# A change to a kernel

A Trainium2 kernel in raw Bass. Each change is traced through the code before it is run; then its result is given, and at the end why.

## The inputs

From the reference program:

~~~python
D_MODEL = 2048
BATCH = 1
SEQ = 512
DEPTH = 1
DEC_BATCH = 8
DEC_SEQ = 8
PAST_LEN = 256
PAGE_SIZE = 128
MIX_WIDTH = D_MODEL
FOX_WIDTH = MIX_WIDTH // 2
FOX_HEAD_DIM = 128
FOX_HEADS = FOX_WIDTH // FOX_HEAD_DIM
FOX_SCALE = FOX_HEAD_DIM ** -0.5
Q_BLOCK = 128
FORGET_BIAS_INIT = 3.0
SSM_WIDTH = MIX_WIDTH - FOX_WIDTH
SSM_CH_PER_GROUP = 16
SSM_GROUPS = SSM_WIDTH // SSM_CH_PER_GROUP
SSM_STATE = 64
IN_SPLITS = (FOX_WIDTH, 2 * FOX_WIDTH, 3 * FOX_WIDTH, 3 * FOX_WIDTH + FOX_HEADS)
IN_WIDTH = 3 * FOX_WIDTH + FOX_HEADS + SSM_WIDTH
PEER_HEADS = 8
PEER_N_KEYS = 128
PEER_N_EXPERTS = PEER_N_KEYS * PEER_N_KEYS
PEER_TOPK = 16
PEER_KEY_DIM = 256
PEER_HALF = PEER_KEY_DIM // 2
PEER_BLOCK = 128
N_MOD = 6
EPS = 1e-6
kernel_name = "hymba_fox_s5_peer_adaln_step"
~~~

The reference program's inputs, by name, type and shape:

~~~text
x_prompt: float32 [1, 512, 2048]
x_sample: float32 [8, 8, 2048]
cache_k: float32 [1, 20, 128, 8, 128]
cache_v: float32 [1, 20, 128, 8, 128]
cache_logf: float32 [1, 20, 128, 8]
state_ssm_re: float32 [1, 8, 64, 64]
state_ssm_im: float32 [1, 8, 64, 64]
page_table: int32 [8, 2]
c_prompt: float32 [1, 2048]
c_sample: float32 [8, 2048]
w_ada: float32 [1, 2048, 12288]
b_ada: float32 [1, 12288]
g_norm1: float32 [1, 2048]
g_norm2: float32 [1, 2048]
w_in: float32 [1, 2048, 4104]
b_forget: float32 [1, 8]
ssm_a_re: float32 [1, 64, 64]
ssm_a_im: float32 [1, 64, 64]
ssm_log_dt: float32 [1, 64]
ssm_b_re: float32 [1, 64, 64, 16]
ssm_b_im: float32 [1, 64, 64, 16]
ssm_c_re: float32 [1, 64, 16, 64]
ssm_c_im: float32 [1, 64, 16, 64]
ssm_d: float32 [1, 1024]
w_glu: float32 [1, 1024, 1024]
b_glu: float32 [1, 1024]
g_attn_out: float32 [1, 1024]
g_ssm_out: float32 [1, 1024]
w_out: float32 [1, 2048, 2048]
peer_w_q: float32 [1, 2048, 2048]
peer_subkeys: float32 [1, 8, 2, 128, 128]
peer_u: float32 [1, 16384, 2048]
peer_v: float32 [1, 16384, 2048]
g_final: float32 [2048]
~~~

## The kernel

This version passes the check below. Parts that the changes do not touch are left out, as marked.

~~~python
import math
from contextlib import ExitStack
import concourse.bass as bass
import concourse.mybir as mybir
from concourse.alu_op_type import AluOpType as ALU
F32 = mybir.dt.float32
F32R = mybir.dt.float32r
BF16 = mybir.dt.bfloat16
I32 = mybir.dt.int32
U32 = mybir.dt.uint32
ACT = mybir.ActivationFunctionType
AX = mybir.AxisListType.X
P = 128
D = 2048
KC = D // P
NPR = 512
DB, DS = 8, 8
NSM = DB * DS
T = NPR + NSM
# ... lines 20 to 23 left out
H = 8
# ... lines 25 to 29 left out
G, NST, CG = 64, 64, 16
# ... lines 31 to 34 left out
GB = P // CG
NGB = G // GB
PH, NK, TK = 8, 128, 16
EPS = 1e-6
NEG = -1e30
# ... lines 40 to 49 stand in the diff
FAR = NMOD // JB - NEAR
EB = 8
NSB = NK // EB
class Chain:
    def __init__(self, eng, sem):
        self.eng, self.sem, self.n, self.base = eng, sem, 0, 0
    def __call__(self, ins):
        ins.then_inc(self.sem, 1)
        self.n += 1
        self.eng.wait_ge(self.sem, self.base + self.n)
    def mark(self, ins):
        ins.then_inc(self.sem, 1)
        self.n += 1
# ... lines 63 to 86 left out
def modulate(nc, I, O, S, C, sem):
    ctx = ExitStack()
    sb = lambda n, s, d=F32: ctx.enter_context(nc.sbuf_tensor(n, s, d))
    ps = lambda n, s, d=F32: ctx.enter_context(nc.psum_tensor(n, s, d))
    NBLK = NEAR
    NR = 4
    with ctx:
        x, mod = sb("x", [P, KC, T]), S["mod"]
        h_hi, h_lo = S["h_hi"], S["h_lo"]
# ... lines 96 to 105 left out
        ps_norm = ps("ps_norm", [P, 2, 512])
# ... lines 107 to 163 left out
        def _(pe):
            pe.wait_ge(silu_done, 1)
            def rows(n):
                if n >= 2:
                    pe.wait_ge(row_copied, n - 1)
                for f in range(2):
                    i = 2 * n + f
                    pe.wait_ge(w_full[i % NR], 16 * (i // NR + 1))
                    for k in range(KC // 2):
                        g, part = k % CT, f * (KC // 2) + k
# ... lines 174 to 198 left out
        def _(dve):
# ... lines 200 to 208 left out
            for c in range(KC):
                ins = dve.tensor_tensor(x[:, c, :], x[:, c, :], rstd[:], ALU.mult)
# ... lines 211 to 229 left out
def project_inputs(nc, I, O, S, C, sem):
    ctx = ExitStack()
    sb = lambda n, s, d=F32: ctx.enter_context(nc.sbuf_tensor(n, s, d))
    ps = lambda n, s, d=F32: ctx.enter_context(nc.psum_tensor(n, s, d))
    with ctx:
        h_hi, h_lo, qkvu, logf = S["h_hi"], S["h_lo"], S["qkvu"], S["logf"]
# ... lines 236 to 242 left out
        mod, c_cols, pick, b_ada = S["mod"], S["c_cols"], S["pick"], S["b_ada"]
# ... lines 244 to 251 left out
        ps_out = [ps(f"ps_proj{q}", [P, 2, 512]) for q in range(2)]
# ... lines 253 to 334 left out
        def _(pe):
            def far_rows(j, e):
                for f in range(2):
                    pe.wait_ge(ada_full[f], 32 * FB * j + 16 * (e + 1))
                    for k in range(KC // CT):
                        part = (2 * (e % 2) + f) * CT + k
# ... lines 341 to 463 left out
def attend_prompt(nc, I, O, S, C, sem):
    ctx = ExitStack()
    sb = lambda n, s, d=F32: ctx.enter_context(nc.sbuf_tensor(n, s, d))
    ps = lambda n, s, d=F32: ctx.enter_context(nc.psum_tensor(n, s, d))
    NQ = NPR // P
    with ctx:
# ... lines 470 to 472 left out
        sel = sb("sel_neg_p", [H, H, P])
# ... lines 474 to 484 left out
        ps_s = [ps(f"ps_s{j}", [P, 512]) for j in range(NQ)]
# ... lines 486 to 666 left out
    sb = lambda n, s, d=F32: ctx.enter_context(nc.sbuf_tensor(n, s, d))
    ps = lambda n, s, d=F32: ctx.enter_context(nc.psum_tensor(n, s, d))
# ... lines 669 to 697 left out
        ps_s = ps("ps_s_s", [P, 512])
        ps_t = ps("ps_t_s", [P, 512])
# ... lines 700 to 942 left out
def s5_layer(nc, I, O, S, C, sem):
# ... lines 944 to 958 left out
    with outer:
# ... lines 960 to 965 left out
        sb = lambda n, s, d=F32: ctx.enter_context(nc.sbuf_tensor(n, s, d))
        ps = lambda n, s, d=F32: ctx.enter_context(nc.psum_tensor(n, s, d))
        with ctx:
# ... lines 969 to 1054 left out
            def _(pe):
                ident = C["ident"]
# ... lines 1057 to 1110 left out
                def step(ins):
                    chain(ins)
                    pool.sem_inc(held, 1)
# ... lines 1114 to 1129 left out
            def _(dve):
# ... lines 1131 to 1211 left out
                        dve.scalar_tensor_tensor(m_rows[:, g, :], C["ident"][:], d_col[:, bass.ds(GB * cb + g, 1)],
                                                 m_raw[:, g, :], ALU.mult, ALU.add).then_inc(m_copied, 1)
                def copy_ends(cb):
                    for x, (bank, done) in enumerate(((ps_b, hs_done), (ps_e, ht_done))):
                        dve.wait_ge(done, cb + 1)
                        for r in range(2):
                            ins = dve.tensor_copy(local[:, :, x, bass.ds(GB * cb + 4 * r, 4)].rearrange("p k g -> p g k"),
# ... lines 1219 to 1232 left out
        sb = lambda n, s, d=F32: ctx.enter_context(nc.sbuf_tensor(n, s, d))
        ps = lambda n, s, d=F32: ctx.enter_context(nc.psum_tensor(n, s, d))
        with ctx:
# ... lines 1236 to 1248 left out
            gate = [sb(f"glu_gate{u}", [P, T]) for u in range(2)]
# ... lines 1250 to 1357 left out
            def _(dve):
# ... lines 1359 to 1401 left out
                def copy_z(cb):
                    dve.wait_ge(z_turned, cb + 1)
                    for r in range(2):
                        ins = dve.tensor_copy(
                            u_all[:, bass.ds(cb, 1), :].rearrange("p c (k t) -> p t (c k)", t=LC)[:, 4 * r:4 * r + 4],
                            ps_z[:, r, 0:4 * CK].rearrange("p (t k) -> p t k", t=4))
                    ins.then_inc(z_copied, 1)
# ... lines 1409 to 1418 left out
                for n in range(NGB):
                    dve.wait_ge(glu_gated, n + 1)
                    dve.tensor_tensor(ssm[:, n, :], u_all[:, n, :], gate[n % 2][:], ALU.mult).then_inc(glu_done, 1)
def merge_and_query(nc, I, O, S, C, sem):
    ctx = ExitStack()
    sb = lambda n, s, d=F32: ctx.enter_context(nc.sbuf_tensor(n, s, d))
    ps = lambda n, s, d=F32: ctx.enter_context(nc.psum_tensor(n, s, d))
    with ctx:
        mod, h_hi, h_lo = S["mod"], S["h_hi"], S["h_lo"]
# ... lines 1428 to 1435 left out
        gated = sb("gated", [P, NSM])
        ident = sb("ident_m", [P, P])
# ... lines 1438 to 1443 stand in the diff
        def carve(n):
            at[0] += n
            return spare[:, at[0] - n:at[0]]
        keys = carve(HX * NK).rearrange("p (x n) -> p x n", x=HX)
        s_sel = carve(NTT * NK).rearrange("p (i n) -> p i n", i=NTT)
        val = carve(NTT * HX * TK).rearrange("p (i x t) -> p i x t", i=NTT, x=HX)
        idx_f = carve(NTT * HX * TK).rearrange("p (i x t) -> p i x t", i=NTT, x=HX)
        val_c = carve(NTT * TK).rearrange("p (i t) -> p i t", i=NTT)
        idx_c = carve(NTT * TK).bitcast(U32).rearrange("p (i t) -> p i t", i=NTT)
        ps_norm = ps("ps_norm2", [P, 2, 512])
        ps_out = [ps(f"ps_out{q}", [P, 2, 512]) for q in range(2)]
        ps_s = ps("ps_sc", [P, 2, 512])
# ... lines 1456 to 1460 left out
        scale_done, xn_done, h_prompt, h_sample, x_out = (
            sem(n) for n in ("scale2_done", "xn2_done", "h2_prompt", "h2_sample", "x1_out"))
        h_hi_done, h_lo_done = sem("h2_hi_done"), sem("h2_lo_done")
# ... lines 1464 to 1469 stand in the diff
        block = ctx.enter_context(nc.Block())
        @block.sync
        def _(sp):
# ... lines 1473 to 1489 left out
            sp.dma_start(S["x1_dram"].rearrange("(k p) t -> p k t", p=P), x[:]).then_inc(x_out, 16)
            sp.wait_ge(x_out, 16)
            sp.wait_ge(xn_done, KC)
            sp.dma_start(keys.rearrange("p x n -> p (x n)"), I["subkeysT"]).then_inc(keys_in, 16)
# ... lines 1494 to 1505 stand in the diff
                act.wait_ge(mix_in, 32)
                for c in range(H):
                    n = part * H + c
# ... lines 1509 to 1511 left out
                act.wait_ge(sq_used, H * (part + 1))
# ... lines 1513 to 1516 left out
            def high_parts(i, u):
                act.wait_ge(w_full[u], 16 * i + 16)
                act.wait_ge(out_done[u], i)
                act.activation(w_hi[u][:], raw[u][:], ACT.Copy).then_inc(hi_done[u], 1)
            high_parts(0, 0)
            high_parts(0, 1)
            for c in range(KC):
                act.wait_ge(mixed, c + 1)
                act.activation(h_hi[:, c, :], h[:, c, :], ACT.Copy).then_inc(m_hi_done, 1)
# ... lines 1526 to 1537 left out
            for c in range(KC):
                act.wait_ge(xn_done, c + 1)
                act.activation(h[:, c, 0:NPR], h[:, c, 0:NPR], ACT.Identity, scale=scale2[:, c, 0:1],
                               bias=mod[:, 3 * KC + c, 0:1]).then_inc(h_prompt, 1)
            act.wait_ge(h_prompt, KC)
# ... lines 1543 to 1548 stand in the diff
            def copy_scores(c):
                act.wait_ge(s_done, c + 1)
                act.wait_ge(s_free, c + 1)
                act.activation(s_sel[:, 0:4, :].rearrange("p i n -> p (i n)"), ps_s[:, 0, :], ACT.Copy
                               ).then_inc(s_copied, 1)
                act.activation(s_sel[:, 4, :], ps_s[:, 1, 0:NK], ACT.Copy).then_inc(s_copied, 1)
            act.wait_ge(x_out, 16)
# ... lines 1556 to 1565 left out
        def _(pe):
# ... lines 1567 to 1573 left out
            def project(first, parts_done):
                with pe.Fori(0, NW) as i:
                    for u in range(2):
                        pe.wait_ge(lo_done[u], i + first + 1)
                        pe.wait_ge(out_read[u], i + first)
# ... lines 1579 to 1588 left out
            pe.wait_ge(std_done, 2)
# ... lines 1590 to 1602 stand in the diff
                    pe.wait_ge(s_copied, 4 * i + 2 * u)
                c = 2 * i + u
                key = keys[:, bass.ds(c, 1), :].rearrange("p c n -> p (c n)") if not isinstance(c, int) else keys[:, c, :]
                for n in range(NTT):
                    mm = pe.matmul(ps_s[:, n // 4, (n % 4) * NK:(n % 4 + 1) * NK], q_st[u][:, COLS[n]:COLS[n] + P], key,
                                   start=True, stop=True)
                mm.then_inc(s_done, 1)
            def queries(i, first):
# ... lines 1611 to 1616 stand in the diff
                        mm = product(pe, ps_out[u], [((w_hi[u][:, k, :], w_lo[u][:, k, :]),
                                                      (h_hi[:, k, :], h_lo[:, k, :]))], k == 0, k == KC - 1)
                        if k == 4:
                            if u == 1:
                                scores(i, 0, first)
                            elif not first:
# ... lines 1623 to 1632 left out
        def _(pool):
            pool.memset(ident[:], 0.0).then_inc(ident_clear, 1)
            pool.wait_ge(ident_clear, 1)
            pool.affine_select(out=ident[:], in_=ident[:], compare_op=ALU.not_equal, fill=1.0,
                               base=0, pattern=[[-1, P]], channel_multiplier=1).then_inc(ident_ready, 1)
        @block.vector
        def _(dve):
# ... lines 1640 to 1661 left out
            with dve.Fori(0, NW) as i:
                step.loop(i, 6)
                for q in range(2):
                    dve.wait_ge(out_done[q], i + 1)
                    c = bass.ds(2 * i + q, 1)
                    gate = mod[:, bass.ds(2 * KC + 2 * i + q, 1), :].rearrange("p c r -> p (c r)")
# ... lines 1668 to 1695 left out
            def copy_out(i):
                dve.wait_ge(out_done[0], NW + i + 1)
                dve.tensor_copy(halves(q_st[0][:]), fold(ps_out[0])).then_inc(out_read[0], 1)
            def copy_tokens(part):
                dve.wait_ge(tok_turned, part + 1)
                dve.tensor_copy(h_tok[:, 2 * part:2 * part + 2, :], ps_norm[:]).then_inc(tok_copied, 1)
            def search(c):
# ... lines 1703 to 1715 left out
                dve.tensor_copy(val[:, :, at_c, :].rearrange("p i c t -> p i (c t)"), val_c[:]).then_inc(s_free, 1)
                dve.tensor_copy(idx_f[:, :, at_c, :].rearrange("p i c t -> p i (c t)"), idx_c[:]).then_inc(found, 1)
            dve.wait_ge(x_out, 16)
# ... lines 1719 to 1728 left out
            copy_out(NW - 1)
# ... lines 1730 to 1741 stand in the diff
    k = 2 if a <= s < b else 1
    return [n + j for j in range(k) if 0 <= n + j < NTURN]
def item_of(n):
    a, b = DOUBLE
    m = n + FIRST
    return m if m < a else a + (m - a) // 2 if m < 2 * b - a else m - (b - a)
def parts_of(s):
    found = []
    for i, at in enumerate(FIRST_PARTS):
# ... lines 1751 to 1762 stand in the diff
    ps = lambda n, s, d=F32: ctx.enter_context(nc.psum_tensor(n, s, d))
# ... lines 1764 to 1766 left out
    NG = 3
    PREP = ((), (), (0,), (1,), (2, 3), (4,), (5, 6), (7,))
    HX = 2 * PH
    Q = NQ_
    BT = TB // Q
    PK = PH * TK
    with ctx:
# ... lines 1774 to 1787 stand in the diff
            def carve(n):
# ... lines 1789 to 1792 left out
        of_at = carver(at[:].rearrange("p b t -> p (b t)"))
        of_gates = carver(gates[:].rearrange("p b j t -> p (b j t)"))
# ... lines 1795 to 1817 stand in the diff
        ps_t = ps_v[0]
# ... lines 1819 to 1821 left out
        at_in, gates_in, gated = sem("at_in"), sem("gates_in"), sem("gated")
        w_hi_done, w_lo_done = sem("w_hi_done"), sem("w_lo_done")
# ... lines 1824 to 1830 stand in the diff
        far, far_sq, rows_done, cols_done, g_sum, g_free = (
            sem(n) for n in ("far", "far_sq", "rows_done", "cols_done", "g_sum", "g_free"))
        g_out = [sem(f"g_out{x}") for x in range(2)]
        ident_clear, ident_ready = sem("ident_e_clear"), sem("ident_e_ready")
# ... lines 1835 to 1838 left out
        def _(sp):
            def load(n):
                if n >= 2:
                    sp.wait_ge(lo_done, n - 1)
                src = I["uT"][n] if n < NK else I["vT"][n - NK]
                sp.dma_start(raw[n % 2][:], src).then_inc(raw_in[n % 2], 16)
# ... lines 1845 to 1851 left out
            def load_a(g):
# ... lines 1853 to 1855 left out
                sp.wait_ge(hits_used, NTT)
                if g:
                    sp.wait_ge(w_lo_done, EB * g)
                sp.dma_start(at[:], S["a_dram"][g * EB:(g + 1) * EB].rearrange("b p t -> p b t")).then_inc(at_in, 16)
# ... lines 1860 to 1882 stand in the diff
            store_a(NK - 1)
            load_a(1)
            load_gates(1)
            for r in range(NK - 2):
                load(NK + r + 2)
# ... lines 1888 to 1890 left out
            for n in range(2):
# ... lines 1892 to 1903 stand in the diff
                pool.tensor_tensor(hit[1], hit[1], bc(idx_of(i)[:, 1:HX:2, :], 2, [P, PH, TK, TK]), ALU.mult
                                   ).then_inc(hits_done, 1)
            def find_far(n):
# ... lines 1907 to 1909 left out
                at_n = slice(Q * n, Q * n + Q)
                pool.tensor_tensor(hot[n % 2], bc(sel[:, 0, at_n], 2, [P, Q, P]), bc(count, 1, [P, Q, P]), ALU.subtract
                                   ).then_inc(far, 1)
            pool.memset(ident, 0.0).then_inc(ident_clear, 1)
# ... lines 1914 to 1920 stand in the diff
                        weigh_hits(i)
                for n in turns_of(s + 1):
# ... lines 1923 to 1938 stand in the diff
            def wait_used(n):
                if n <= NK:
                    act.wait_ge(used, n)
                else:
                    act.wait_ge(chunk_done, CV * (n - NK))
            def split(n):
# ... lines 1945 to 1947 left out
                act.activation(hi[n % 2], raw[n % 2][:].rearrange("p (k c) -> p k c", k=KC), ACT.Copy).then_inc(hi_done, 1)
            def gelu(s):
# ... lines 1950 to 1952 left out
                act.activation(wt[s % 2][:], ps_u[s % 2][:, 0:ND], ACT.Gelu_apprx_tanh).then_inc(a_done, 1)
# ... lines 1954 to 1956 left out
            def copy_turned(i):
                act.wait_ge(t_done, i)
                act.activation(sel[:, :, P * (i - 1):P * i], ps_t[:, 0:3 * P].rearrange("p (n t) -> p n t", n=3),
                               ACT.Copy).then_inc(t_copied, 1)
            def copy_gates(n):
# ... lines 1962 to 1966 left out
                act.activation(out[k % 2][:, :, t:t + Q].rearrange("p j t -> p t j"),
                               ps_g[n % 2][:].rearrange("p (t j) -> p t j", t=Q), ACT.Copy).then_inc(g_free, 1)
# ... lines 1969 to 1971 left out
            def one_hot(n):
                act.wait_ge(far_sq, n + 1)
                act.activation(hot[n % 2], hot[n % 2], ACT.Relu, scale=-1.0, bias=1.0).then_inc(rows_done, 1)
            def split_w(g, b):
                act.wait_ge(gated, g * EB + b + 1)
                wait_used(NK + QV * (g - 1) if g else NK)
                act.activation(slot(h_hi, (g % 2) * EB + b), at[:, b, :], ACT.Copy).then_inc(w_hi_done, 1)
            act.sem_inc(g_free, 2)
            split(0)
            for s in range(NK):
                split(s + 1)
                if s:
                    gelu(s - 1)
# ... lines 1985 to 1991 stand in the diff
                    copy_gates(n)
# ... lines 1993 to 1995 left out
                    one_hot(n)
# ... lines 1997 to 2003 stand in the diff
                    split(NK + r + 1)
# ... lines 2005 to 2009 left out
        def _(pe):
# ... lines 2011 to 2020 left out
            def turn_tops(i):
                pe.wait_ge(ident_ready, 1)
                pe.wait_ge(res_part, 2 * i + 2)
                pe.wait_ge(hits_used, i + 1)
# ... lines 2025 to 2031 stand in the diff
                pe.wait_ge(cols_done, Q * n + Q)
# ... lines 2033 to 2036 left out
            def items(lo_s, hi_s, turns):
                with pe.Fori(lo_s // 2, hi_s // 2) as i:
                    for u in range(2):
                        item_u(2 * i + u, u)
                        for n, par in turns(i, u):
                            spread(n, par)
            def unit_v(r, u, g, q, par, skip):
                pe.wait_ge(lo_done, r + NK + 1)
# ... lines 2045 to 2059 left out
            one = lambda i, u: [(2 * i + (u - FIRST), u)]
# ... lines 2061 to 2064 left out
            items(2, TURNED[0], none)
            turn_tops(1)
            items(TURNED[0], FIRST, none)
            items(FIRST, TURNED[1], one)
# ... lines 2069 to 2076 stand in the diff
            items(last, NK, none)
            for q in range(QV):
# ... lines 2079 to 2086 left out
        def _(dve):
            step = Chain(dve, v_step)
            def split(n):
                dve.wait_ge(hi_done, n + 1)
                dve.tensor_tensor(lo[n % 2], raw[n % 2][:].rearrange("p (k c) -> p k c", k=KC), hi[n % 2].bitcast(F32),
                                  ALU.subtract).then_inc(lo_done, 1)
# ... lines 2093 to 2098 stand in the diff
                elif part <= 5:
                    for x in range(PH):
                        if part == 1:
                            step.mark(dve.max(top[:, x, 0:8], cand[:, x, :]))
                        elif part == 2:
                            step.mark(dve.max_index(pos[:, x, 0:8], top[:, x, 0:8], cand[:, x, :]))
# ... lines 2105 to 2112 left out
                elif part == 6:
# ... lines 2114 to 2119 left out
                    dve.tensor_tensor(diff, top, top[:, :, 0:1].broadcast_to([P, PH, TK]), ALU.subtract).then_inc(top_done, 1)
# ... lines 2121 to 2127 left out
                elif part == 8:
                    dve.tensor_reduce(res[0], hit[0], AX, ALU.add).then_inc(res_part, 1)
# ... lines 2130 to 2132 left out
                    dve.tensor_tensor(res[2], diff, bc(tot[:], 2, [P, PH, TK]), ALU.mult).then_inc(res_part, 1)
                else:
                    dve.wait_ge(hits_done, i + 1)
                    dve.tensor_reduce(res[1], hit[1], AX, ALU.add).then_inc(hits_used, 1)
# ... lines 2137 to 2145 stand in the diff
                    dve.wait_ge(g_sum, n - 1)
                for j in range(Q):
# ... lines 2148 to 2165 stand in the diff
                    dve.wait_ge(at_in, 16 * (g + 1))
                    dve.wait_ge(gates_in, 16 * (g + 1))
                w = at[:, b, :].rearrange("p (b t) -> p b t", t=TB)
                dve.tensor_tensor(w, w, gates[:, :, b, :], ALU.mult).then_inc(gated, 1)
            def split_w(g, b):
                dve.wait_ge(w_hi_done, g * EB + b + 1)
                dve.tensor_tensor(slot(h_lo, (g % 2) * EB + b), at[:, b, :], slot(h_hi, (g % 2) * EB + b).bitcast(F32),
                                  ALU.subtract).then_inc(w_lo_done, 1)
            def add(r, c):
                n, b = CV * r + c, CV * (r % QV) + c
                dve.wait_ge(chunk_done, n + 1)
                if r >= QV:
# ... lines 2178 to 2189 stand in the diff
                    weigh_columns(n)
            for b in range(EB):
                gate(0, b)
# ... lines 2193 to 2195 left out
            dve.tensor_tensor(tok_w[:], tok_w[:], e_gate[:], ALU.mult).then_inc(tok_gated, 1)
            dve.wait_ge(tok_gated, 1)
            dve.wait_ge(acc_clear, 1)
            for r in range(NK):
# ... lines 2200 to 2203 left out
                for b in blocks:
                    gate(g, b)
                if r + 1 < NK:
                    split(NK + r + 1)
# ... lines 2208 to 2222 stand in the diff
        ident = sb("ident_f", [P, P])
# ... lines 2224 to 2229 stand in the diff
        ident_clear, ident_ready, turned = sem("ident_f_clear"), sem("ident_f_ready"), sem("tok_turned_f")
        v_step = sem("fin_v_step")
# ... lines 2232 to 2244 left out
        def _(pool):
            pool.memset(ident[:], 0.0).then_inc(ident_clear, 1)
# ... lines 2247 to 2252 stand in the diff
                act.wait_ge(added, c + 1)
                if c >= 2:
                    act.wait_ge(sq_used, c - 1)
                act.activation(sq[c % 2][:], x[:, c, :], ACT.Square).then_inc(sq_done, 1)
            act.wait_ge(sq_used, KC)
            act.activation(halves(std[:]), fold(ps_norm), ACT.Sqrt, scale=1.0 / D, bias=C["eps"][:, 0:1]
# ... lines 2259 to 2267 stand in the diff
                pe.wait_ge(sq_done, c + 1)
                for a in range(2):
                    mm = pe.matmul(ps_norm[:, a, 0:HT], C["ones"][:], sq[c % 2][:, a * HT:(a + 1) * HT],
# ... lines 2271 to 2273 left out
        def _(dve):
            step = Chain(dve, v_step)
            gate = mod[:, 5 * KC:6 * KC, :]
            for n in range(4):
                c4 = slice(4 * n, 4 * n + 4)
                dve.wait_ge(x_in[n], 16)
                dve.wait_ge(turned, n + 1)
# ... lines 2281 to 2290 stand in the diff
            dve.wait_ge(g_in, 16)
            dve.wait_ge(added, KC)
# ... lines 2293 to 2296 left out
def set_constants(nc, I, O, S, C, sem):
    ready = sem(f"{C["ident"].name}_ready")
    with nc.Block() as block:
        @block.gpsimd
        def _(pool):
            pool.memset(C["eps"][:], EPS).then_inc(ready, 1)
            pool.memset(C["ones"][:], 1.0).then_inc(ready, 1)
            pool.memset(C["ident"][:], 0.0).then_inc(ready, 1)
# ... lines 2305 to 2310 left out
    def sem(name):
        used.append(nc.alloc_semaphore(name=name))
        return used[-1]
# ... lines 2314 to 2316 left out
def build(nc, I, O):
    tile = lambda n, s: nc.sbuf_tensor(n, s, F32)
    scratch = lambda n, s: nc.dram_tensor(n, s, F32).ap()
# ... lines 2320 to 2326 stand in the diff
        with tile("ident_a", [P, P]) as C["ident"], tile("qkvu", [P, 4 * H, T]) as S["qkvu"], \
                tile("logf", [H, T]) as S["logf"]:
            stage(nc, set_constants, *args)
            with nc.sbuf_tensor("h_hi", [P, KC, T], F32R) as S["h_hi"], \
                    nc.sbuf_tensor("h_lo", [P, KC, T], F32R) as S["h_lo"], \
# ... lines 2332 to 2337 left out
                stage(nc, attend_sample, *args)
# ... lines 2339 to 2347 stand in the diff
    import numpy as np
    f = {n: np.asarray(a) for n, a in inputs.items()}
    cols = lambda v, n: np.ascontiguousarray(v.reshape(n, P).T)
    a = {}
    a["xT"] = np.concatenate([f["x_prompt"].reshape(NPR, D), f["x_sample"].reshape(NSM, D)]).T
# ... lines 2353 to 2372 left out
    hr, hi = (f[n][0].transpose(2, 0, 1).reshape(NST, DB * G) for n in ("state_ssm_re", "state_ssm_im"))
# ... lines 2374 to 2384 left out
    own = np.eye(H, dtype=np.float32)
# ... lines 2386 to 2398 left out
def kernel(**inputs):
# ... lines 2400 to 2403 left out
    arrays, I, O = {}, {}, {}
    for name, a in layout(inputs).items():
        arrays["in_" + name] = a
        I[name] = nc.dram_tensor("in_" + name, a.shape, mybir.dt.from_np(a.dtype), kind="ExternalInput").ap()
# ... lines 2408 to 2418 left out
    one = lambda a, *s: np.ascontiguousarray(a).reshape(1, *s)
# ... lines 2420 to 2422 left out
~~~

## The check

Each version is built for the chip and then run in the instruction-level simulator with its race detector on. The run must end, and the outputs must be finite and agree with the reference within bounds. A version can fail by a data race, a semaphore race, a deadlock, NaN or inf, wrong values, a read of memory that it has not written, or a refusal by the build. The simulator fills memory that was never written with NaN and refuses most reads of bytes that still belong to an earlier tile.

## Change 1, to the kernel above

~~~diff
--- before.py
+++ after.py
@@ -40,10 +40,11 @@
 WB = 512
 TB = 16
 NTT = 5
-ND = 448
-NSP = T - ND
+ND = 384
+NX = T - P - ND
+GX = P // NX
 NTB = ND // TB
-COLS = (ND, 0, P, 2 * P, 3 * P)
+COLS = (T - P, 0, P, 2 * P, ND)
 CT, CG_ = 4, 32
 JB = WB // P
 NEAR = 2 * KC // JB
@@ -1438,6 +1439,7 @@
         q_st = [sb(f"q_store{u}", [P, T]) for u in range(2)]
         sq = [q_st[u][:] for u in range(2)]
         h_tok = x[:, 0:4, 0:4 * P]
+        h_ext = h[0:NX, 0:4, 0:4 * P]
         HX = 2 * PH
         spare = x[:, 4:KC, :].rearrange("p k t -> p (k t)")
         at = [0]
@@ -1464,6 +1466,7 @@
         keys_in, s_done, s_copied, s_free, found, held = (
             sem(n) for n in ("keys_in", "sc_done", "sc_copied", "sc_free", "sc_found", "sc_held"))
         tok_turned, tok_copied = sem("tok_turned"), sem("tok_copied")
+        ext_turned, ext_copied = sem("ext_turned"), sem("ext_copied")
         ident_clear, ident_ready = sem("ident_m_clear"), sem("ident_m_ready")
         v_step = sem("merge_v_step")
         NW = KC // 2
@@ -1494,12 +1497,14 @@
             with sp.Fori(0, NW - 1) as i:
                 for u in range(2):
                     load(i + NW + 1, u)
+            sp.wait_ge(ext_copied, 2)
+            sp.dma_start(S["ext_dram"].rearrange("p (a n) -> p a n", a=4), h_ext).then_inc(x_out, 16)
             sp.wait_ge(found, HX)
             sp.dma_start(S["val_dram"], val.rearrange("p i x t -> p (i x t)")).then_inc(x_out, 16)
             sp.dma_start(S["idx_dram"], idx_f.rearrange("p i x t -> p (i x t)")).then_inc(x_out, 16)
             sp.wait_ge(tok_copied, 2)
             sp.dma_start(S["tok_dram"].rearrange("p (a n) -> p a n", a=4), h_tok).then_inc(x_out, 16)
-            sp.wait_ge(x_out, 64)
+            sp.wait_ge(x_out, 80)
         @block.scalar
         def _(act):
             for part in range(2):
@@ -1543,6 +1548,11 @@
             act.wait_ge(h_sample, 1)
             for c in range(KC):
                 act.activation(h_hi[:, c, :], h[:, c, :], ACT.Copy).then_inc(h_hi_done, 1)
+            act.wait_ge(tok_turned, 1)
+            act.wait_ge(ext_turned, 2)
+            act.wait_ge(h_lo_done, 4)
+            for part, turned in enumerate((ps_out[1], ps_s)):
+                act.activation(h_ext[:, 2 * part:2 * part + 2, :], turned[0:NX], ACT.Copy).then_inc(ext_copied, 1)
             def copy_out(i):
                 act.wait_ge(out_done[1], NW + i + 1)
                 act.activation(halves(q_st[1][:]), fold(ps_out[1]), ACT.Copy).then_inc(out_read[1], 1)
@@ -1590,13 +1600,20 @@
             add_squares(KC, KC)
             def turn_tokens(part):
                 for c in range(H):
-                    mm = pe.transpose(ps_norm[:, c // 4, (c % 4) * P:(c % 4 + 1) * P], h[:, part * H + c, ND:T], ident[:])
+                    mm = pe.transpose(ps_norm[:, c // 4, (c % 4) * P:(c % 4 + 1) * P], h[:, part * H + c, T - P:T], ident[:])
                 mm.then_inc(tok_turned, 1)
+            def turn_extra(part, out):
+                for c in range(H):
+                    mm = pe.transpose(out[0:NX, c // 4, (c % 4) * P:(c % 4 + 1) * P], h[:, part * H + c, ND:ND + NX],
+                                      ident[:])
+                mm.then_inc(ext_turned, 1)
             pe.wait_ge(std_done, 3)
             pe.wait_ge(h_prompt, KC)
             pe.wait_ge(h_sample, 1)
             pe.wait_ge(ident_ready, 1)
             turn_tokens(0)
+            turn_extra(0, ps_out[1])
+            turn_extra(1, ps_s)
             def scores(i, u, first):
                 pe.wait_ge(out_read[u], i + NW + 1)
                 if not first:
@@ -1611,6 +1628,8 @@
                 for u in range(2):
                     pe.wait_ge(lo_done[u], i + NW + 1)
                     pe.wait_ge(out_read[u], i + NW)
+                    if first and u == 1:
+                        pe.wait_ge(ext_copied, 2)
                     for k in range(KC):
                         if u == 0:
                             pe.wait_ge(h_lo_done, k + 1)
@@ -1730,12 +1749,15 @@
             search(HX - 2)
             search(HX - 1)
             copy_tokens(1)
-FIRST, DOUBLE, DOTS = 14, (48, 64), 6
+FIRST, DOUBLE = 20, (48, 64)
+DOTS, EARLY, LATE = 7, 15, 124
 NQ_ = 4
 NTURN = ND // NQ_
-FIRST_PARTS = (0, 5, 12, 24, 36)
+FIRST_PARTS = (0, 6, 20, 36, 64)
 NPART = 10
-TURNED = (12, 24, 36, 48)
+TURNED = (18, 32, 48)
+FOLD = 76
+NDOT = P + NX
 def turns_of(s):
     a, b = DOUBLE
     n = s - FIRST if s < a else 2 * s - a - FIRST if s < b else s + b - a - FIRST
@@ -1751,12 +1773,14 @@
         pace = 2 if i < 2 else 1
         found += [(i, p) for p in range(NPART) if at + p // pace == s]
     return found
-def dots_of(s):
-    extra = P - (NK - DOTS)
-    lo = NK - 2 * extra - 4
-    k = s - DOTS if s < lo else 2 * s - lo - DOTS if s < lo + extra else s + extra - DOTS
-    n = 2 if lo <= s < lo + extra else 1
-    return [k + j for j in range(n)] if s >= DOTS else []
+def dots_by(s):
+    first = EARLY - DOTS + 1
+    if s <= EARLY:
+        return max(s - DOTS + 1, 0)
+    return min(NDOT, first + ((s - EARLY) * (NDOT - first) + LATE - EARLY - 1) // (LATE - EARLY))
+def adds_of(r):
+    n = r * NDOT // P
+    return [(m, m // 3 * 2 + m % 3 if m % 3 < 2 else P + m // 3) for m in range(n, (r + 1) * NDOT // P)]
 def experts(nc, I, O, S, C, sem):
     ctx = ExitStack()
     sb = lambda n, s, d=F32: ctx.enter_context(nc.sbuf_tensor(n, s, d))
@@ -1774,14 +1798,15 @@
         acc, h_hi, h_lo, h_tok = S["acc"], S["h_hi"], S["h_lo"], S["h_tok"]
         e_idx, e_gate = S["e_idx"], S["e_gate"]
         raw = [sb(f"raw{n}", [P, D]) for n in range(2)]
-        hi = [sb("part_hi", [P, KC, P], F32R)[:], h_hi[:, :, ND:T]]
-        lo = [sb("part_lo", [P, KC, P], F32R)[:], h_lo[:, :, ND:T]]
+        h_ext = S["h_ext"]
+        hi = [sb("part_hi", [P, KC, P], F32R)[:], h_hi[:, :, ND:ND + P]]
+        lo = [sb("part_lo", [P, KC, P], F32R)[:], h_lo[:, :, ND:ND + P]]
         wt = [sb(f"wt{n}", [P, ND]) for n in range(2)]
         at = sb("at", [P, EB, ND])
         gates = sb("gates", [P, NTB, EB, TB])
         rows = [sb(f"exp_row{n}", [P, D]) for n in range(NG)]
-        tok_a, tok_w = sb("tok_a", [P, P]), sb("tok_w", [P, P])
-        sel = sb("sel", [P, 3, (NTT - 1) * P])
+        tok_a, tok_w = sb("tok_a", [P, NDOT]), sb("tok_w", [P, NDOT])
+        sel, half_sel = sb("sel", [P, 3, ND]), sb("half_sel", [P, 2, P])
         number, tot = sb("number_sel", [P, TK]), sb("tot_sel", [P, PH])
         def carver(flat):
             used = [0]
@@ -1795,23 +1820,24 @@
         of_acc = carver(acc[:].rearrange("p k t -> p (k t)"))
         heads = lambda ap: ap.rearrange("p (h k) -> p h k", h=PH)
         cand = of_at(PH * TK * TK)
-        val = of_at(NTT * HX * TK)
+        val = [of_at(HX * TK) for n in range(2)]
         top, diff = heads(of_at(PK)), heads(of_at(PK))
         hit = [cand, of_gates(PH * TK * TK)]
         cand = cand.rearrange("p (h x) -> p h x", h=PH)
         hit = [x.rearrange("p (h a b) -> p h a b", h=PH, a=TK) for x in hit]
-        idx_f = of_gates(NTT * HX * TK)
+        idx_f = [of_gates(HX * TK) for n in range(2)]
         count = of_gates(P)
         out = [of_acc(NK * TB).rearrange("p (j t) -> p j t", t=TB) for n in range(2)]
         hot = [of_acc(Q * P).rearrange("p (j t) -> p j t", j=Q) for n in range(2)]
         colm = [of_acc(Q * P).rearrange("p (j t) -> p j t", j=Q) for n in range(2)]
-        pos = heads(of_acc(PK).bitcast(U32))
-        half = [heads(of_acc(PK).bitcast(U32)) for n in range(2)]
-        half_f = [heads(of_acc(PK)) for n in range(2)]
-        res = [heads(of_acc(PK)) for n in range(3)]
-        ident = tok_w[:]
-        val_of = lambda i: val[:, i * HX * TK:(i + 1) * HX * TK].rearrange("p (x t) -> p x t", x=HX)
-        idx_of = lambda i: idx_f[:, i * HX * TK:(i + 1) * HX * TK].rearrange("p (x t) -> p x t", x=HX)
+        pos_flat, half_flat = of_at(PK), [half_sel[:, n, :] for n in range(2)]
+        pos, half = heads(pos_flat.bitcast(U32)), [heads(x.bitcast(U32)) for x in half_flat]
+        half_f = [heads(of_at(PK)), heads(pos_flat)]
+        res_flat = [of_gates(PK) for n in range(3)]
+        res = [heads(x) for x in res_flat]
+        ident = tok_w[:, 0:P]
+        val_of = lambda i: val[i % 2].rearrange("p (x t) -> p x t", x=HX)
+        idx_of = lambda i: idx_f[i % 2].rearrange("p (x t) -> p x t", x=HX)
         ps_u = [ps(f"ps_u{n}", [P, 512]) for n in range(2)]
         ps_v = [ps(f"ps_v{n}", [P, 512]) for n in range(NBK)]
         ps_g = [ps(f"ps_gate{n}", [P, 512]) for n in range(2)]
@@ -1824,7 +1850,8 @@
         chunk_done, acc_done, acc_clear = sem("chunk_done"), sem("acc_done"), sem("acc_clear")
         row_in, row_used = [sem(f"row_in{n}") for n in range(NG)], sem("row_used")
         tok_in, tok_gelu, tok_gated = sem("tok_in"), sem("tok_gelu"), sem("tok_gated")
-        tops_in, e_ready = sem("tops_in"), sem("e_ready")
+        tops_in, tile_in, e_ready = sem("tops_in"), [sem(f"tile_in{n}") for n in range(2)], sem("e_ready")
+        ext_ready, ext_folded = sem("ext_ready"), sem("ext_folded")
         top_done, e_done, hits_found, hits_done, hits_used, res_part = (
             sem(n) for n in ("top_done", "e_sel_done", "hits_found", "hits_done", "hits_used", "res_part"))
         t_done, t_copied = sem("sel_turned"), sem("sel_copied")
@@ -1860,23 +1887,42 @@
             def load_gates(g):
                 for x in range(2):
                     sp.wait_ge(g_out[x], 16 * NTB // 2)
+                sp.wait_ge(ext_folded, 32 * GX)
                 sp.dma_start(gates[:].rearrange("p b j t -> p (b j t)"),
                              S["gates_dram"][g].rearrange("p b n -> p (b n)")).then_inc(gates_in, 16)
-            sp.dma_start(val, S["val_dram"]).then_inc(tops_in, 16)
-            sp.dma_start(idx_f, S["idx_dram"]).then_inc(tops_in, 16)
+            def load_tile(i):
+                if i >= 2:
+                    sp.wait_ge(hits_used, i - 1)
+                for part, src in ((val, S["val_dram"]), (idx_f, S["idx_dram"])):
+                    sp.dma_start(part[i % 2], src[:, i * HX * TK:(i + 1) * HX * TK]).then_inc(tile_in[i % 2], 16)
+            def fold_extra():
+                sp.wait_ge(ext_ready, 1)
+                for x in range(GX):
+                    part, slots = slice(x * NX, (x + 1) * NX), slice(x * NX, (x + 1) * NX)
+                    sp.dma_start(e_idx[part, P:NDOT], res_flat[1][0:NX, slots].bitcast(U32)).then_inc(ext_folded, 16)
+                    sp.dma_start(e_gate[part, P:NDOT], res_flat[2][0:NX, slots]).then_inc(ext_folded, 16)
+            load_tile(0)
             load(0)
             load(1)
+            load_tile(1)
             sp.dma_start(number[:], I["number"]).then_inc(tops_in, 16)
             sp.dma_start(count, I["count"]).then_inc(tops_in, 16)
             sp.dma_start(h_tok[:], S["tok_dram"]).then_inc(tok_in, 16)
+            for x in range(GX):
+                sp.dma_start(h_ext[x * NX:(x + 1) * NX, :], S["ext_dram"]).then_inc(tok_in, 16)
             for s in range(NK):
                 load(s + 2)
+                for i in range(2, NTT):
+                    if s == FIRST_PARTS[i - 2] + NPART + 2:
+                        load_tile(i)
+                if s == FOLD:
+                    fold_extra()
                 if s:
                     store_a(s - 1)
                 for k in range(NTB):
                     if item_of(BT * k + BT - 1) + 2 == s:
                         store_gates(k)
-                if s == DOUBLE[1]:
+                if s == FOLD + 1:
                     load_a(0)
                 if s == item_of(NTURN - 1) + 4:
                     load_gates(0)
@@ -1892,12 +1938,15 @@
                 sp.wait_ge(a_out[n], 16 * NK // 2)
         @block.gpsimd
         def _(pool):
+            adds = [at_n for r in range(NK) for m, at_n in adds_of(r)]
             def gather(n):
                 if n >= NG:
                     pool.wait_ge(row_used, n - NG + 1)
-                table = I["peer_u"] if n < P else I["peer_v"]
+                table, at_n = (I["peer_u"], n) if n < NDOT else (I["peer_v"], adds[n - NDOT])
+                if n == P:
+                    pool.wait_ge(ext_folded, 32 * GX)
                 pool.indirect_dma_start(rows[n % NG][:], None, table,
-                                        bass.IndirectOffsetOnAxis(ap=e_idx[:, n % P:n % P + 1], axis=0)
+                                        bass.IndirectOffsetOnAxis(ap=e_idx[:, at_n:at_n + 1], axis=0)
                                         ).then_inc(row_in[n % NG], 16)
             def weigh_hits(i):
                 pool.wait_ge(hits_found, i + 1)
@@ -1914,7 +1963,7 @@
             pool.wait_ge(ident_clear, 1)
             pool.affine_select(out=ident, in_=ident, compare_op=ALU.not_equal, fill=1.0,
                                base=0, pattern=[[-1, P]], channel_multiplier=1).then_inc(ident_ready, 1)
-            pool.wait_ge(tops_in, 64)
+            pool.wait_ge(tops_in, 32)
             for s in range(NK):
                 for i, p in parts_of(s):
                     if p == 6:
@@ -1923,16 +1972,13 @@
                     find_far(n)
                 if s == DOTS - 1:
                     pool.wait_ge(e_ready, 1)
-                    for t in (s + 1, s + 2):
-                        for k in dots_of(t):
-                            gather(k)
-                if s >= DOTS - 1 and s + 3 < NK:
-                    for k in dots_of(s + 3):
-                        gather(k)
+                if s >= DOTS - 1:
+                    for n in range(dots_by(s - 1) + NG if s >= DOTS else 0, min(dots_by(s) + NG, NDOT)):
+                        gather(n)
             for x in range(2):
                 pool.wait_ge(g_out[x], 16 * NTB // 2)
             pool.memset(acc[:], 0.0).then_inc(acc_clear, 1)
-            for n in range(P, 2 * P):
+            for n in range(NDOT, 2 * NDOT):
                 gather(n)
         @block.scalar
         def _(act):
@@ -1985,7 +2031,7 @@
                 for i, p in parts_of(s):
                     if p == 7:
                         raise_gates(i)
-                for i in range(1, NTT):
+                for i in range(1, NTT - 1):
                     if s == TURNED[i - 1]:
                         copy_turned(i)
                 for n in turns_of(s - 1):
@@ -1997,7 +2043,7 @@
             gelu(NK - 1)
             for b in range(EB):
                 split_w(0, b)
-            act.wait_ge(row_used, P)
+            act.wait_ge(row_used, NDOT)
             act.activation(tok_w[:], tok_a[:], ACT.Gelu_apprx_tanh).then_inc(tok_gelu, 1)
             for r in range(NK):
                 if r + 1 < NK:
@@ -2025,7 +2071,7 @@
                 if i > 1:
                     pe.wait_ge(t_copied, i - 1)
                 for n in range(3):
-                    mm = pe.transpose(ps_t[:, n * P:(n + 1) * P], res[n].rearrange("p h k -> p (h k)"), ident)
+                    mm = pe.transpose(ps_t[:, n * P:(n + 1) * P], res_flat[n], ident)
                 mm.then_inc(t_done, 1)
             def spread(n, u):
                 pe.wait_ge(rows_done, n + 1)
@@ -2069,8 +2115,6 @@
             turn_tops(2)
             items(TURNED[1], TURNED[2], one)
             turn_tops(3)
-            items(TURNED[2], TURNED[3], one)
-            turn_tops(4)
             items(a, b, two)
             last = item_of(NTURN - 1) + 1
             items(b, last, late)
@@ -2093,6 +2137,7 @@
             def second(i, part):
                 full = [P, PH, TK, TK]
                 if part == 0:
+                    dve.wait_ge(tile_in[i % 2], 32 * (i // 2 + 1))
                     step(dve.tensor_tensor(cand.rearrange("p h (a b) -> p h a b", a=TK),
                                            bc(val_of(i)[:, 0:HX:2, :], 3, full), bc(val_of(i)[:, 1:HX:2, :], 2, full), ALU.add))
                     dve.sem_inc(held, 1)
@@ -2137,9 +2182,14 @@
                     if i == 0:
                         dve.wait_ge(res_part, 2)
                         dve.wait_ge(hits_used, 1)
-                        step.mark(dve.tensor_copy(e_gate[:], res[2].rearrange("p h k -> p (h k)")))
+                        step.mark(dve.tensor_copy(e_gate[:, 0:P], res_flat[2]))
                         step(dve.scalar_tensor_tensor(res[0], res[0], float(NK), res[1], ALU.mult, ALU.add))
-                        dve.tensor_copy(e_idx[:], res[0].rearrange("p h k -> p (h k)")).then_inc(e_ready, 1)
+                        dve.tensor_copy(e_idx[:, 0:P], res_flat[0]).then_inc(e_ready, 1)
+                    if i == NTT - 1:
+                        dve.wait_ge(res_part, 2 * NTT)
+                        dve.wait_ge(hits_used, NTT)
+                        step(dve.scalar_tensor_tensor(res[0], res[0], float(NK), res[1], ALU.mult, ALU.add))
+                        dve.tensor_copy(res_flat[1].bitcast(U32), res_flat[0]).then_inc(ext_ready, 1)
             def weigh_columns(n):
                 dve.wait_ge(t_copied, Q * n // P + 1)
                 if n >= 2:
@@ -2148,18 +2198,20 @@
                     t = Q * n + j
                     dve.tensor_scalar(colm[n % 2][:, j, :], count, sel[:, 1, t:t + 1], sel[:, 2, t:t + 1], ALU.is_equal,
                                       ALU.mult).then_inc(cols_done, 1)
-            def token_dot(k):
-                dve.wait_ge(row_in[k % NG], 16 * (k // NG + 1))
-                dve.tensor_tensor_reduce(out=rows[k % NG][:], in0=rows[k % NG][:], in1=h_tok[:], scale=1.0, scalar=0.0,
-                                         op0=ALU.mult, op1=ALU.add, accum_out=tok_a[:, k:k + 1]).then_inc(row_used, 1)
-            def token_add(k):
-                n = P + k
+            def token_dot(n):
+                dve.wait_ge(row_in[n % NG], 16 * (n // NG + 1))
+                own = h_tok if n < P else h_ext
+                dve.tensor_tensor_reduce(out=rows[n % NG][:], in0=rows[n % NG][:], in1=own[:], scale=1.0, scalar=0.0,
+                                         op0=ALU.mult, op1=ALU.add, accum_out=tok_a[:, n:n + 1]).then_inc(row_used, 1)
+            def token_add(m, at_n):
+                n = NDOT + m
+                own = h_tok if at_n < P else h_ext
                 dve.wait_ge(row_in[n % NG], 16 * (n // NG + 1))
                 dve.wait_ge(row_used, n)
-                if k == 0:
-                    ins = dve.tensor_scalar(h_tok[:], rows[n % NG][:], tok_w[:, 0:1], None, ALU.mult)
+                if at_n in (0, P):
+                    ins = dve.tensor_scalar(own[:], rows[n % NG][:], tok_w[:, at_n:at_n + 1], None, ALU.mult)
                 else:
-                    ins = dve.scalar_tensor_tensor(h_tok[:], rows[n % NG][:], tok_w[:, k:k + 1], h_tok[:], ALU.mult, ALU.add)
+                    ins = dve.scalar_tensor_tensor(own[:], rows[n % NG][:], tok_w[:, at_n:at_n + 1], own[:], ALU.mult, ALU.add)
                 ins.then_inc(row_used, 1)
             def gate(g, b):
                 if b == 0:
@@ -2178,12 +2230,12 @@
                     dve.wait_ge(acc_done, n - CV * QV + 1)
                 dve.tensor_tensor(acc[:, b, :], ps_v[n % NBK][:, 0:ND], acc[:, b, :], ALU.add).then_inc(acc_done, 1)
             split(0)
-            dve.wait_ge(tops_in, 64)
-            dve.wait_ge(tok_in, 16)
+            dve.wait_ge(tops_in, 32)
+            dve.wait_ge(tok_in, 16 * (GX + 1))
             for s in range(NK):
                 split(s + 1)
-                for k in dots_of(s):
-                    token_dot(k)
+                for n in range(dots_by(s - 1), dots_by(s)):
+                    token_dot(n)
                 for i, part in parts_of(s):
                     second(i, part)
                 for n in turns_of(s + 1):
@@ -2208,15 +2260,16 @@
                 for b in blocks:
                     split_w(g, b)
                 add(r, 0)
-                token_add(r)
+                for m, at_n in adds_of(r):
+                    token_add(m, at_n)
             add(NK - 1, CV - 1)
 def finish(nc, I, O, S, C, sem):
     ctx = ExitStack()
     sb = lambda n, s, d=F32: ctx.enter_context(nc.sbuf_tensor(n, s, d))
     ps = lambda n, s, d=F32: ctx.enter_context(nc.psum_tensor(n, s, d))
-    NP = NPR - ND
+    NP = NPR - (T - P)
     with ctx:
-        acc, mod, tok = S["acc"], S["mod"], S["h_tok"]
+        acc, mod, tok, ext = S["acc"], S["mod"], S["h_tok"], S["h_ext"]
         x = sb("x2", [P, KC, T])
         sq = [sb(f"sq3_{u}", [P, T]) for u in range(2)]
         std, rstd, g_f = sb("std3", [P, T]), sb("rstd3", [P, T]), sb("g_f", [P, KC])
@@ -2224,6 +2277,9 @@
         gated = sb("gated_f", [P, 4, NSM])
         ps_norm = ps("ps_norm3", [P, 2, 512])
         ps_tok = [ps(f"ps_tok{n}", [P, 4, P]) for n in range(4)]
+        ps_ext = [ps(f"ps_ext{n}", [P, H, NX]) for n in range(2)]
+        both = sb("both_f", [P, NX])
+        extra = sb("extra_f", [P, 4, NX])
         x_in, g_in, added = [sem(f"x2_in{n}") for n in range(4)], sem("g_f_in"), sem("x2_added")
         sq_done, sq_used, std_done, y_done, y_out = (sem(n) for n in ("sq3_done", "sq3_used", "std3_done", "y_done_f",
                                                                       "y_out"))
@@ -2247,6 +2303,8 @@
             pool.wait_ge(ident_clear, 1)
             pool.affine_select(out=ident[:], in_=ident[:], compare_op=ALU.not_equal, fill=1.0,
                                base=0, pattern=[[-1, P]], channel_multiplier=1).then_inc(ident_ready, 1)
+            pool.wait_ge(ident_ready, 1)
+            pool.tensor_tensor(both[:], ident[:, 0:NX], ident[:, NX:2 * NX], ALU.add).then_inc(ident_ready, 1)
         @block.scalar
         def _(act):
             for c in range(KC):
@@ -2259,9 +2317,10 @@
                            ).then_inc(std_done, 1)
         @block.tensor
         def _(pe):
-            pe.wait_ge(ident_ready, 1)
+            pe.wait_ge(ident_ready, 2)
             for c in range(KC):
-                mm = pe.transpose(ps_tok[c // 4][:, c % 4, :], tok[:, c * P:(c + 1) * P], ident[:])
+                pe.transpose(ps_tok[c // 4][:, c % 4, :], tok[:, c * P:(c + 1) * P], ident[:])
+                mm = pe.matmul(ps_ext[c // H][:, c % H, :], ext[:, c * P:(c + 1) * P], both[:], start=True, stop=True)
                 if c % 4 == 3:
                     mm.then_inc(turned, 1)
             for c in range(KC):
@@ -2281,10 +2340,14 @@
                 step(dve.tensor_tensor(gated[:].rearrange("p c (b t) -> p c b t", b=DB),
                                        ps_tok[n][:, :, NP:P].rearrange("p c (b t) -> p c b t", b=DB),
                                        bc(gate[:, c4, 1:NC_], 3, [P, 4, DB, DS]), ALU.mult))
-                step(dve.tensor_tensor(x[:, c4, NPR:T], x[:, c4, NPR:T], gated[:], ALU.add))
+                step.mark(dve.tensor_tensor(x[:, c4, NPR:T], x[:, c4, NPR:T], gated[:], ALU.add))
+                dve.wait_ge(turned, n // 2 * 2 + 2)
+                step(dve.tensor_tensor(extra[:], ps_ext[n // 2][:, 4 * n % H:4 * n % H + 4, :],
+                                       gate[:, c4, 0:1].broadcast_to([P, 4, NX]), ALU.mult))
+                step(dve.tensor_tensor(x[:, c4, ND:T - P], x[:, c4, ND:T - P], extra[:], ALU.add))
                 for c in range(4 * n, 4 * n + 4):
-                    step.mark(dve.scalar_tensor_tensor(x[:, c, ND:NPR], ps_tok[n][:, c % 4, 0:NP], gate[:, c, 0:1],
-                                                       x[:, c, ND:NPR], ALU.mult, ALU.add))
+                    step.mark(dve.scalar_tensor_tensor(x[:, c, T - P:NPR], ps_tok[n][:, c % 4, 0:NP], gate[:, c, 0:1],
+                                                       x[:, c, T - P:NPR], ALU.mult, ALU.add))
                     dve.scalar_tensor_tensor(x[:, c, 0:ND], acc[:, c, :], gate[:, c, 0:1], x[:, c, 0:ND],
                                              ALU.mult, ALU.add).then_inc(added, 1)
             dve.wait_ge(std_done, 1)
@@ -2320,7 +2383,7 @@
     S = {"att_dram": scratch("att_scratch", [FW, T]), "ssm_dram": scratch("ssm_scratch", [SW, T]),
          "x1_dram": scratch("x1_scratch", [D, T]), "val_dram": scratch("val_scratch", [P, NTT * 2 * PH * TK]), "idx_dram": scratch("idx_scratch", [P, NTT * 2 * PH * TK]),
          "gates_dram": scratch("gates_scratch", [NSB, P, NTB, EB * TB]), "a_dram": scratch("a_scratch", [NK, P, ND]),
-         "tok_dram": scratch("tok_scratch", [P, D])}
+         "tok_dram": scratch("tok_scratch", [P, D]), "ext_dram": scratch("ext_scratch", [NX, D])}
     C = {}
     args = (I, O, S, C)
     with tile("eps", [P, 1]) as C["eps"], tile("ones", [P, P]) as C["ones"], tile("mod", [P, NMOD, NC_]) as S["mod"]:
@@ -2339,9 +2402,10 @@
             stage(nc, s5_layer, *args)
         with nc.sbuf_tensor("h2_hi", [P, KC, T], F32R) as S["h_hi"], \
                 nc.sbuf_tensor("h2_lo", [P, KC, T], F32R) as S["h_lo"], \
-                nc.sbuf_tensor("e_idx", [P, P], U32) as S["e_idx"], tile("e_gate", [P, P]) as S["e_gate"]:
+                nc.sbuf_tensor("e_idx", [P, NDOT], U32) as S["e_idx"], tile("e_gate", [P, NDOT]) as S["e_gate"]:
             stage(nc, merge_and_query, *args)
-            with tile("acc", [P, KC, ND]) as S["acc"], tile("h_tok", [P, D]) as S["h_tok"]:
+            with tile("acc", [P, KC, ND]) as S["acc"], tile("h_tok", [P, D]) as S["h_tok"], \
+                    tile("h_ext", [P, D]) as S["h_ext"]:
                 stage(nc, experts, *args)
                 stage(nc, finish, *args)
 def layout(inputs):
~~~

### Trace

1. Hunks in order.
- Constants: ND=384, NX=576-128-384=64, GX=2, NTB=24, COLS=(448,0,128,256,384).
- merge_and_query: view `h_ext` of h, semaphores `ext_turned`/`ext_copied`, an extra store on `x_out` (final 80), two ACT copies, `turn_extra` into ps_out[1] and ps_s, a PE wait in `queries`.
- Schedule constants, `dots_by`, `adds_of`, NDOT=192.
- experts: `h_ext`, hi/lo slices, tok_a/tok_w widths, sel, half_sel, new carving, `tile_in`, `ext_ready`, `ext_folded`.
- SP: `load_tile`, `fold_extra`, later `load_a(0)`.
- Pool: gather ranges. ACT and PE: three turned tiles. DVE: tile wait, extra index block, dots and adds.
- finish: `both`, `extra`, two `ps_ext` banks. build: ext_dram, wider e_idx/e_gate, `h_ext` tile.

2. Does `turn_extra` overwrite live PSUM? It follows `pe.wait_ge(std_done, 3)` and `h_prompt, KC`. Those depend on squares of the mixed x, and hence on DVE's reads of the projection banks. ps_s has no earlier printed use in the stage. Each output is `out[0:NX, c // 4, ...]`, 64 by 128, with c//4 in {0,1}; legal. The next writers are the product into ps_out[1] and `scores(i, 0, first)` at k=4, both under u==1. `if first and u == 1: pe.wait_ge(ext_copied, 2)` precedes both, and u==0 writes only ps_out[0] because `elif not first` skips scores.

3. Is h still read when ACT writes chunks 0 to 3? The readers are ACT's h_hi copies, DVE's h_lo (`h_lo_done, 4`), `turn_tokens(0)` (`tok_turned, 1`) and both extras (`ext_turned, 2`). `turn_tokens(1)` reads chunks 8 to 15. Part p writes chunks 2p, 2p+1 with d=1024p+128c+row, so "p (a n)" gives natural order. A cycle would need DVE to wait, before h_lo chunk 4, for an ACT op after these copies; DVE's lines 1668 to 1695 are left out, so this stays a small residual risk.

4. Can `x_out` be met by the wrong DMA? SP runs `sp.wait_ge(x_out, 16)` before it issues the ext store, so the first 16 come wholly first. The total is 16+16+16+16+16=80, matching the last wait.

5. Carving in floats. at holds 8*384=3072: cand 2048, val 512, top and diff 256, pos 128, half_f[0] 128, sum 3072. gates holds 24*8*16=3072: hit 2048, idx_f 512, count 128, res 384, sum 3072. acc holds 16*384=6144: out 4096, hot 1024, colm 1024, sum 6144. All fit exactly.

6. Space in experts. Saved bytes per partition: acc 4096, at 2048, gates 2048, wt 512, sel 1536, sum 10240. Added: h_ext 8192, tok_a/tok_w 512, half_sel 1024, e_idx/e_gate 512, sum 10240. Growth is zero. merge grows by 512 bytes; its total cannot be formed because lines 1428 to 1435 are left out.

7. half_f[1] shares bytes with pos. Is pos still needed? Both are scratch of the tile search. Tiles run at s=0..4, 6..10, 20..29, 36..45, 64..73, never overlapping. The lines that make the halves (2105 to 2119) are left out, so the order inside part 6 is not shown; half itself has its own buffer, which lets both halves be taken before pos is reused.

8. Tile slots. `load_tile(2)` runs at s=12 needing hits_used 1 (DVE s=4); tile 3 at s=18 needing 2 (s=10); tile 4 at s=32 needing 3 (s=29). DVE waits `32 * (i // 2 + 1)`: 32, 32, 64, 64, 96, the full count of both DMAs in a slot. Pool's idx_f read follows `hits_found`, which DVE raises after that wait. hits_used i-1 also covers both readers of the reused slot.

9. Turns. turns_of: s=20 gives 0, s=47 gives 27, s=48 gives 28,29, s=63 gives 58,59, s=64 gives 60, s=99 gives 95. PE turns tiles before items 18, 32, 48; the first turns of tiles 1, 2, 3 are spread at 20, 50, 68. `t_copied, Q * n // P + 1` peaks at 380//128+1=3, matching three copies. Loop bounds 18, 20, 32, 48, 64, 100 are even, as `lo_s // 2` needs.

10. Dots. dots_by(6)=0, (7)=1, (15)=9, (16)=11, (84)=125, (85)=127, (124)=192. dots_by(6)=0, so Pool at s=6 gathers 0,1,2; at s=7 gathers 3 and waits row_used 3-3+1=1, given by dot 0 on DVE at s=7. At most two dots fall in one s, and three rows are already requested ahead, so DVE never needs a gather of the same s. Dot 0 precedes `second` and the turns in DVE's loop, and Pool's hit and turn work precedes its gathers. No cycle closes here.

11. Extra indices. Tile 4 finishes at s=73; DVE waits res_part 10 and hits_used 5, `step` completes the scaled add before res_flat[1] is overwritten, then raises ext_ready. SP folds at s=76 into e_idx and e_gate columns 128..191, four DMAs, 64 counts. gather(128) falls at Pool s=85 after `ext_folded, 32 * GX`. DVE's later read of e_gate is behind row_in of that gather. Gathers before it read only columns below 128, so the bytes are disjoint.

12. When are the carved regions released? `load_a(0)` at s=77 waits hits_used 5; nothing in at is read afterwards, since the extra block reads only res. `load_gates(0)` at 99+4=103 waits g_out 192 on each parity and ext_folded 64. All count reads precede the last gates store, and res is covered by the fold.

13. Adds. m=0,1,2,3 map to 0,1,128,2; m=191 maps to 191, so 0..191 are each covered once. r=0 takes m=0, r=1 takes 1,2, r=127 takes 190,191. `gather` and `token_add` both take slot `n % NG` of the same n, which keeps the row slots aligned. `at_n in (0, P)` initialises both sums; `row_used, n` orders each add after the previous. The h_ext dots are over, since tok_w needs row_used 192.

14. finish. ps_norm3 takes 2 banks, ps_tok 4, ps_ext 2: all 8. Each ps_ext is 8*64*4=2048 bytes, one bank. Repeated start matmuls clear bits, not data, as the Trainium skill's PSUM page states, and nothing accumulates. Could DVE read ps_ext while PE writes that bank? `dve.wait_ge(turned, n // 2 * 2 + 2)` waits for all eight columns. PE completes matmuls in order, so an increment on the last covers the transposes. `both` sums the two partition halves; PE waits ident_ready 2. Token columns 384:448, 448:512 and 512:576 meet without gaps.

15. Operands: `pool.tensor_tensor` into both is SBUF only; the extra product takes one PSUM input; the U32 fold copies equal dtypes. The removed NSP appears in no printed line.

16. Every traced count closes and no printed line shows a fault. The riskiest access is the indirect gather from e_idx column 128 on, closed by `pool.wait_ge(ext_folded, 32 * GX)`. The residual risk lies in left-out lines: the half_f alias, merge space and DVE's order before h_lo. The forecast is a pass.

Verdict before the run: it passes the check (chance of passing: 81 in 100).

### Result

The version passed the check. It also gave the right result on a Trainium2 chip.

## Why change 1 passed

A near version failed with a data race:

~~~text
PsumBankConflict: PSUM bank conflict (core 0): DVE READ(ps_ext0) and the earlier PE WRITE(ps_ext0) both use PSUM bank 6, partitions 0-31, and nothing orders them: the earlier instruction is PE instruction #21078 and engine DVE is only synchronized with PE instructions through #21070.
Prior Instruction I-18601 :  PE Matmult out=[dt.float32@ps_ext0_set+448:[[512, 128], [1, 64]]] in=[dt.float32@both_f_set:[[64, 128], [1, 64]], dt.float32@h_ext_set+896:[[2048, 128], [1, 128]]] start_tensor_calc=True stop_tensor_calc=True tile_size=(128, 128) tile_position=(0, 0)  update:S[tok_turned_f]++1
[cut]
~~~

From that version to this one:

~~~diff
--- before.py
+++ after.py
@@ -2342,4 +2342,5 @@
                                        bc(gate[:, c4, 1:NC_], 3, [P, 4, DB, DS]), ALU.mult))
                 step.mark(dve.tensor_tensor(x[:, c4, NPR:T], x[:, c4, NPR:T], gated[:], ALU.add))
+                dve.wait_ge(turned, n // 2 * 2 + 2)
                 step(dve.tensor_tensor(extra[:], ps_ext[n // 2][:, 4 * n % H:4 * n % H + 4, :],
                                        gate[:, c4, 0:1].broadcast_to([P, 4, NX]), ALU.mult))
~~~

The easiest place to break was the new pair of `ps_ext` banks in `finish`. `[P, H, NX]` is 8*64*4 = 2048 bytes per partition, one whole bank, so eight columns of PE's first loop share it. `turned` rises once per four columns. That is enough for `ps_tok`, which has a bank for every four columns, so `dve.wait_ge(turned, n + 1)` protects it. It is not enough for `ps_ext`: at n = 0, DVE would read columns 0 to 3 while PE still writes 4 to 7.

The near version shows this. Its message names DVE's read of `ps_ext0` and the PE write at `+448`, which is 7*64, column 7. DVE was synchronized only through PE #21070; #21078 is eight instructions later, four columns of one transpose and one matmul each.

The only differing line, `dve.wait_ge(turned, n // 2 * 2 + 2)`, asks for 2, 2, 4, 4, so a whole bank is written before it is read. No cycle follows: that PE loop waits only for `ident_ready`, so all four increments come.

The rule is in the message and in the Trainium skill's PSUM page: two engines on one bank and quadrant must be ordered, even at disjoint columns.

The trace in hindsight. Step 14 decided it: it asked whether DVE could read `ps_ext` while PE writes that bank, and closed it with the wait that the near version lacks. Step 16 instead named the gather from `e_idx` column 128 as the riskiest access; that was a ranking, and its closing line does stand.

The recount gives the same dots, turns, carvings and 10240 bytes saved and added.

Steps 3, 6 and 7 left doubts on omitted lines: DVE's order before `h_lo_done`, merge space and the `half_f` alias with `pos`. The passing run shows no deadlock, refusal or wrong value from them. Step 2 also leaned on partly omitted lines for the earlier readers of `ps_out[1]`. The chip result is stated separately and is right.

To carry over. When a change adds a PSUM tile filled in the same loop as others but packed with more columns per bank, check that the reader's wait covers every PE write to that bank, not just the columns it reads.
